# A change to a kernel

A Trainium2 kernel in raw Bass for eight cores. Each change is traced through the code before it is run; then its result is given, and at the end why.

## The inputs

From the reference program:

~~~python
D_MODEL = 1024
BATCH = 8
SEQ = 2048
DEPTH = 2
DEC_BATCH = 128
DEC_SEQ = 8
PAST_LEN = 16384
PAGE_SIZE = 128
MIX_WIDTH = D_MODEL
POOL_WIDTH = MIX_WIDTH // 2
CONV_WIDTH = MIX_WIDTH - POOL_WIDTH
POOL_WINDOWS = (2, 4, 8, 16)
N_POOL_GROUPS = len(POOL_WINDOWS)
POOL_GC = POOL_WIDTH // N_POOL_GROUPS
POOL_BUF = max(POOL_WINDOWS) - 1
CONV_K = 3
CONV_BUF = CONV_K - 1
N_CONV_HEADS = 8
D_FF = 4 * D_MODEL
PLE_DIM = 256
IN_COLS = POOL_WIDTH + 3 * CONV_WIDTH
EPS = 1e-6
kernel_name = "hybrid_pool_shortconv_decoder_step"
def setup_inputs(seed: int = 0) -> dict:
    key = jax.random.key(seed)
    ks = jax.random.split(key, 24)
    n = lambda k, s, sc=1.0: jax.random.normal(k, s, jnp.float32) * sc
    return {
        "x_prompt": n(ks[0], (BATCH, SEQ, D_MODEL)),
        "x_sample": n(ks[1], (DEC_BATCH, DEC_SEQ, D_MODEL)),
        "state_pool": n(ks[2], (DEPTH, DEC_BATCH, POOL_BUF, POOL_WIDTH)),
        "state_conv": n(ks[3], (DEPTH, DEC_BATCH, CONV_BUF, CONV_WIDTH)),
        "p_prompt": n(ks[4], (DEPTH, BATCH, SEQ, PLE_DIM)),
        "p_sample": n(ks[5], (DEPTH, DEC_BATCH, DEC_SEQ, PLE_DIM)),
        "norm_mix": 1.0 + n(ks[6], (DEPTH, D_MODEL), 0.05),
        "w_in": n(ks[7], (DEPTH, D_MODEL, IN_COLS), D_MODEL ** -0.5),
        "pool_w": n(ks[8], (DEPTH, N_POOL_GROUPS, POOL_GC, POOL_GC), POOL_GC ** -0.5),
        "pool_scale": 1.0 + n(ks[9], (DEPTH, POOL_WIDTH), 0.1),
        "conv_w": n(ks[10], (DEPTH, CONV_K, CONV_WIDTH), CONV_K ** -0.5),
        "conv_b": n(ks[11], (DEPTH, CONV_WIDTH), 0.02),
        "w_out": n(ks[12], (DEPTH, MIX_WIDTH, D_MODEL), MIX_WIDTH ** -0.5),
        "norm_mlp": 1.0 + n(ks[13], (DEPTH, D_MODEL), 0.05),
        "w_up": n(ks[14], (DEPTH, D_MODEL, D_FF), D_MODEL ** -0.5),
        "w_down": n(ks[15], (DEPTH, D_FF, D_MODEL), D_FF ** -0.5),
        "norm_ple": 1.0 + n(ks[16], (DEPTH, D_MODEL), 0.05),
        "w_ple_gate": n(ks[17], (DEPTH, D_MODEL, D_MODEL), D_MODEL ** -0.5),
        "w_ple_proj": n(ks[18], (DEPTH, PLE_DIM, D_MODEL), PLE_DIM ** -0.5),
        "norm_f": 1.0 + n(ks[19], (D_MODEL,), 0.05),
    }
~~~

## The kernel

This version passes the check below. Parts that the changes do not touch are left out, as marked.

~~~python
import numpy as np
from contextlib import ExitStack
import concourse.bass as bass
import concourse.mybir as mybir
from concourse.bass_utils import run_bass_kernel_spmd
F32 = mybir.dt.float32
BF16 = mybir.dt.bfloat16
AF = mybir.ActivationFunctionType
ALU = mybir.AluOpType
NCORES = 8
D = 1024
KT = 8
SEQ = 2048
NS = 128
NSEQ = 16
DSEQ = 8
DEPTH = 2
DFF = 4096
PLE = 256
EPS = 1e-6
POOL_BUF = 15
CONV_BUF = 2
HE = POOL_BUF + 1
ER = POOL_BUF + DSEQ
CR = CONV_BUF + DSEQ
TW = [512, 512, 512, 512, 128]
TOFF = [0, 512, 1024, 1536, 2048]
NTOK = SEQ + NS
NT = 5
SMP = 4
NSLOT = 9
V_NMIX, V_NMLP, V_NPLE, V_NF, V_PSC, V_CW, V_CB = 0, 16, 32, 48, 56, 64, 88
NVEC = 96
class Ch:
    def __init__(self, name):
        self.name = name
        self.count = 0
        self.sem = None
class Buf:
    __slots__ = ("w", "r", "arena")
    def __init__(self, arena=False):
        self.w = {}
        self.r = {}
        self.arena = arena
def _merge(dst, src):
    for c, v in src.items():
        if dst.get(c, 0) < v:
            dst[c] = v
class Prog:
    ENGS = ["pe", "act", "dve", "pool", "sp"]
    def __init__(self):
        self.engs = {n: Ch(n) for n in self.ENGS}
        self.progs = {n: [] for n in self.ENGS}
        self.waited = {n: {} for n in self.ENGS}
        self.chans = []
        self.barrier = {}
        self.arena_bufs = []
    def chan(self, name):
        c = Ch(name)
        self.chans.append(c)
        return c
    def abuf(self):
        b = Buf(arena=True)
        self.arena_bufs.append(b)
        return b
    def stage_barrier(self):
        for b in self.arena_bufs:
            _merge(self.barrier, b.w)
            _merge(self.barrier, b.r)
    def op(self, eng, fn, reads=(), writes=(), signal=True, chan=None):
        need = {}
        for b in reads:
            _merge(need, b.w)
        for b in writes:
            _merge(need, b.w)
            _merge(need, b.r)
            if b.arena:
                _merge(need, self.barrier)
        waits = []
        wd = self.waited[eng]
        pe_ch = self.engs["pe"]
        for c, v in need.items():
            if eng == "pe" and c is pe_ch:
                continue
            if wd.get(c, 0) < v:
                waits.append((c, v))
                wd[c] = v
        if chan is not None:
            chan.count += 16
            tok = {chan: chan.count}
            sig = (chan, 16)
        else:
            ch = self.engs[eng]
            tok = {ch: ch.count + 1}
            if signal:
                ch.count += 1
                sig = (ch, 1)
            else:
                sig = None
        self.progs[eng].append((waits, fn, sig))
        for b in reads:
            _merge(b.r, tok)
        for b in writes:
            b.w = dict(tok)
            b.r = {}
        return tok
class Agenda:
    def __init__(self):
        self.now = 0.0
        self.items = []
        self.n = 0
    def after(self, ahead, fn):
        self.n += 1
        self.items.append((self.now + ahead, self.n, fn))
    def advance(self, by):
        to = self.now + by
        while self.items:
            it = min(self.items, key=lambda z: (z[0], z[1]))
            if it[0] > to:
                break
            self.items.remove(it)
            self.now = it[0]
            it[2]()
        self.now = to
    def drain(self):
        while self.items:
            it = min(self.items, key=lambda z: (z[0], z[1]))
            self.items.remove(it)
            self.now = max(self.now, it[0])
            it[2]()
def build():
    nc = bass.Bass("TRN2", target_bir_lowering=False)
    dt_in = lambda name, shape: nc.dram_tensor(name, shape, F32, kind="ExternalInput").ap()
    dt_out = lambda name, shape: nc.dram_tensor(name, shape, F32, kind="ExternalOutput").ap()
# ... lines 135 to 153 left out
    P = Prog()
    A = Agenda()
    es = ExitStack()
    with es:
        sb = lambda name, shape, dt: es.enter_context(nc.sbuf_tensor(name, shape, dt))
        h = [sb(f"h{t}", [128, KT, TW[t]], F32) for t in range(NT)]
        xn = [sb(f"xn{t}", [128, KT, TW[t]], BF16) for t in range(NT)]
        fm_all = sb("fm", [128, KT * NTOK], BF16)
        fm = [fm_all[:, KT * TOFF[t]:KT * (TOFF[t] + TW[t])].rearrange("p (k n) -> p k n", k=KT) for t in range(NT)]
        ring = sb("ring", [128, NSLOT, KT * 256], BF16)
        pE = sb("pE", [128, 2176], F32)
# ... lines 165 to 167 left out
        EH = sb("EH", [128, 4, NSEQ * POOL_BUF], F32)
        CVH = sb("CVH", [128, DEPTH, 4, NSEQ * CONV_BUF], F32)
# ... lines 170 to 172 left out
        vec = sb("vec", [128, NVEC], F32)
        ones = sb("ones", [128, 128], BF16)
        invcnt = sb("invcnt", [128, 16], F32)
        pwb = sb("pwb", [128, 4, 128], BF16)
        sqs = sb("sqs", [128, KT, NS], BF16)
        arena = sb("arena", [128, 2600], F32)
        psum = [es.enter_context(nc.psum_tensor(f"ps{i}", [128, 512], F32)) for i in range(8)]
        af = lambda off, n: arena[:, off:off + n]
        E_T = [pE[:, i * 528:(i + 1) * 528] for i in range(4)]
        T_T = [af(0, 528), af(528, 528)]
        CV_T = [af(1056, 516), af(1572, 516)]
        Z_T = af(2088, 512)
        R_T = [af(0, 512), af(512, 512), af(1024, 512), af(1536, 512)]
        G_T = [af(0, 512), af(512, 512)]
        TMP_T = [af(1024, 512), af(1536, 512)]
        yt = [fm_all[:, i * 8192:(i + 1) * 8192].bitcast(F32).rearrange("p (k n) -> p k n", k=KT) for i in range(2)]
        hB = [[Buf() for _ in range(NT)] for _ in range(KT)]
        xnB = [[Buf() for _ in range(NT)] for _ in range(KT)]
        fmB = [[Buf() for _ in range(NT)] for _ in range(KT)]
        psB = [Buf() for _ in range(8)]
        slotB = [Buf() for _ in range(NSLOT)]
        lateB = [Buf() for _ in range(4)]
        by_col = [False] * NSLOT
        foldB = [Buf() for _ in range(4)]
        sqfB = [[Buf(), Buf()] for _ in range(3)]
        sqaB = [Buf() for _ in range(2)]
        sqf_free = [0, 1, 2]
        sq_bufs = [(sqf[:, i, :].bitcast(BF16)[:, j * 512:j * 512 + 512], sqfB[i][j:j + 1], i + 3 * j) for j in range(2) for i in range(3)]
        sq_bufs += [(fm[t][:, k, :], [fmB[k][t]], 6 + 2 * t + k) for t in (2, 3) for k in (2, 3)]
        sqsB = [Buf() for _ in range(KT)]
        EHB, vecB, onesB, invB, pwbB = [Buf() for _ in range(4)], Buf(), Buf(), Buf(), Buf()
        CVHB = [[Buf() for _ in range(4)] for _ in range(DEPTH)]
        carryEB = [Buf() for _ in range(4)]
        carryCVB = [Buf() for _ in range(4)]
        carrySB = [Buf() for _ in range(4)]
        EB = [P.abuf() for _ in range(4)]
        EhB = [P.abuf() for _ in range(4)]
        TB = [P.abuf() for _ in range(2)]
        CVB = [P.abuf() for _ in range(2)]
        CVhB = [P.abuf() for _ in range(2)]
        ZB = P.abuf()
        RB = [P.abuf() for _ in range(4)]
        GB = [P.abuf() for _ in range(2)]
        TMPB = [P.abuf() for _ in range(2)]
        pTB = P.abuf()
        ytB = [[Buf() for _ in range(KT)] for _ in range(2)]
        st = dict(bank=0, tmp=0, sq=0, sqa=0, norm=0, r=0, g=0, e=0, cv=0, x=0)
        reserved = set()
        def rot(key, n):
            i = st[key]
            st[key] = (i + 1) % n
            return i
        def next_bank():
            while True:
                b = rot("bank", 8)
                if b not in reserved:
                    return b
        ring_ch = [P.chan(f"ring{i}") for i in range(NSLOT)]
        late_ch = [P.chan(f"late{i}") for i in range(4)]
        x_ch = [P.chan(f"x{i}") for i in range(14)]
        misc_ch = [P.chan(f"mi{i}") for i in range(3)]
        eh_ch, pw_ch, p_ch = P.chan("eh"), P.chan("pw"), P.chan("p")
        st_ch = [P.chan(f"st{i}") for i in range(4)]
        y_ch = [P.chan(f"y{i}") for i in range(4)]
        def vcol(c):
            return vec[:, c:c + 1]
        wq = []
        for l in range(DEPTH):
            for half in range(2):
                wq += [w_in[l, part * 2 + half] for part in (0, 2, 3, 1)]
            wq += [w_out[l, i] for i in range(4)]
            for q in range(4):
                wq += [w_up[l, q * 4 + i] for i in range(4)] + [w_down[l, q * 4 + i] for i in range(4)]
            wq += [w_ple[l]] + [w_gate[l, i] for i in range(4)]
        ws = dict(issued=0, taken=0, free=[True] * NSLOT, slot={}, limit=4)
        w_in_at = {i for i, w in enumerate(wq) if w.shape[0] == 2}
        def first_blocks():
            for cc in range(2):
                for i in range(4):
                    o = slice(cc * KT * 128, (cc + 1) * KT * 128)
                    P.op("pool", lambda e, i=i, cc=cc, o=o: e.dma_start(out=ring[:, i, o], in_=wq[i][cc]),
                         reads=[hB[1][0]] if i + cc == 0 else [], writes=[lateB[i] if cc else slotB[i]], chan=(late_ch if cc else ring_ch)[i])
            for i in range(4):
                ws["slot"][i] = i
                ws["free"][i] = False
                by_col[i] = True
            ws["issued"] = 4
        def ws_pump():
            while ws["issued"] < min(ws["limit"], len(wq)) and any(ws["free"]):
                i = ws["issued"]
                s_ = ws["free"].index(True)
                ws["slot"][i] = s_
                by_col[s_] = i in w_in_at
                if by_col[s_]:
                    dst, src = ring[:, s_, :].rearrange("p (c n) -> p c n", c=2), wq[i].rearrange("c p n -> p c n")
                else:
                    dst, src = ring[:, s_, :], wq[i].rearrange("p a b -> p (a b)")
                P.op("pool", lambda e, dst=dst, src=src: e.dma_start(out=dst, in_=src),
                     writes=[slotB[s_]] + lateB[s_:s_ + 1], chan=ring_ch[s_])
                ws["free"][s_] = False
                ws["issued"] += 1
        def ws_more(limit):
            ws["limit"] = limit
            ws_pump()
        def ws_take():
            i = ws["taken"]
            ws["taken"] += 1
            assert i < ws["issued"], "weight block not yet issued"
            return ws["slot"][i]
        def ws_free(s_):
            ws["free"][s_] = True
            ws_pump()
        def wcol(s_, cc, k):
            o = (cc * KT + k) * 128 if by_col[s_] else k * 256 + cc * 128
            return ring[:, s_, o:o + 128]
        def mm(b, o, w, lhs, lB, rhs, rB, start, stop):
            P.op("pe", lambda e: e.matmul(psum[b][:, o:o + w], lhsT=lhs, rhs=rhs, start=start, stop=stop),
                 reads=lB + rB, writes=[psB[b]], signal=stop)
        held = set()
        xn_is = [None] * NT
        def sB(s_, cc):
            return [slotB[s_]] + (lateB[s_:s_ + 1] if cc else [])
        def proj(s_, cc, act, actB, t, want=None, also=(), part=None):
            assert want is None or xn_is[t] == want, "activations not yet normalized"
            lo, tw = part or (0, TW[t])
            b = next_bank()
            for k in range(KT):
                mm(b, 0, tw, wcol(s_, cc, k), sB(s_, cc) + list(also), act[t][:, k, lo:lo + tw], [actB[k][t]], k == 0, k == KT - 1)
            return b
        def step(t, n=KT, part=None):
            A.advance(n * ((part[1] if part else TW[t]) / 2400.0 + 0.0025))
        def load_x(t, parts=2, after=()):
            src = x_s if t == SMP else x_p[t]
            n = KT // parts
            for i in range(parts):
                ks = slice(i * n, i * n + n)
                P.op("sp", lambda e, src=src, t=t, ks=ks: e.dma_start(out=h[t][:, ks, :], in_=src[:, ks, :]),
                     reads=list(after), writes=[hB[k][t] for k in range(i * n, i * n + n)], chan=x_ch[rot("x", 14)])
        P.op("pool", lambda e: e.memset(ones[:], 1.0), writes=[onesB])
        P.op("act", lambda e: e.activation(out=sqs[:, 0, 0:1], in_=ones[:, 0:1], func=AF.Square), reads=[onesB], writes=[sqsB[0]])
        P.op("sp", lambda e: e.dma_start(out=vec[:], in_=vecs), writes=[vecB], chan=misc_ch[0])
        load_x(0, 4)
        for i in range(16):
            P.op("pool", lambda e, i=i: e.memset(invcnt[:, i:i + 1], 1.0 / (i + 1)), writes=[invB])
        first_blocks()
        load_x(SMP, 1, after=[slotB[3]])
        load_x(1, 4)
        P.op("sp", lambda e: e.dma_start(out=EH[:], in_=sp_in[0]), writes=EHB, chan=eh_ch)
        P.op("sp", lambda e: e.dma_start(out=CVH[:], in_=sc_in), writes=CVHB[0] + CVHB[1], chan=misc_ch[1])
        for t in range(2, 4):
            load_x(t)
        stage = fm_all[:, KT * TOFF[3] + 6 * 512:KT * TOFF[3] + 8 * 512].bitcast(F32)
        P.op("sp", lambda e: e.dma_start(out=stage, in_=pool_w[0].rearrange("p a b -> p (a b)")), writes=[fmB[6][3], fmB[7][3]], chan=pw_ch)
        class Norm:
            def __init__(self, t, gbase, dst, dstB, extra=(), gathered=False, part=None, head=None):
                self.t, self.gbase, self.dst, self.dstB, self.extra = t, gbase, dst, dstB, list(extra)
                self.lo, self.tw = part or (0, TW[t])
                self.head, self.waiting, self.rooted = head, [], False
                self.b = None
                self.done = 0
                self.gathered = gathered and t != SMP
            def square(self, k, eng="act"):
                t, lo, tw = self.t, self.lo, self.tw
                if t == SMP:
                    q = (sqs[:, k, :], [sqsB[k]], 20 + k)
                else:
                    q = self.buffer()
                assert q[2] not in held, "squares not yet summed"
                held.add(q[2])
                if eng == "act":
                    P.op("act", lambda e: e.activation(out=q[0][:, 0:tw], in_=h[t][:, k, lo:lo + tw], func=AF.Square),
                         reads=[hB[k][t]], writes=q[1])
                else:
                    P.op("dve", lambda e: e.tensor_tensor(out=q[0], in0=h[t][:, k, :], in1=h[t][:, k, :], op=ALU.mult),
                         reads=[hB[k][t]], writes=q[1])
                return q
            def buffer(self):
                if not self.gathered:
                    return sq_bufs[rot("sq", len(sq_bufs))]
                i = sqf_free.pop(0)
                return (sqf[:, i, :], sqfB[i], i)
            def gather(self, k, q):
                if k == 0:
                    self.acc = q
                    return None
                acc = self.acc
                o = acc
                if k == KT - 1:
                    i = rot("sqa", 2)
                    o = (sqa[:, i, :], [sqaB[i]], 30 + i)
                P.op("pool", lambda e: e.tensor_tensor(out=o[0], in0=acc[0], in1=q[0], op=ALU.add),
                     reads=acc[1] + q[1], writes=o[1])
                for z in [q] + ([acc] if k == KT - 1 else []):
                    held.discard(z[2])
                    sqf_free.append(z[2])
                return o
            def stat(self, q):
                tw = self.tw
                if self.b is None:
                    self.b = next_bank()
                    reserved.add(self.b)
                n = 1 if self.gathered else KT
                b, first, last = self.b, self.done == 0, self.done == n - 1
                held.discard(q[2])
                self.done += 1
                P.op("pe", lambda e: e.matmul(psum[b][:, 0:tw], lhsT=ones[:], rhs=q[0][:, 0:tw], start=first, stop=last),
                     reads=q[1] + [onesB], writes=[psB[b]])
                if last and self.head is None:
                    self.finish()
                return last
            def finish(self):
                self.ln()
                for n in self.waiting:
                    n.ln()
                self.exp()
                for n in self.waiting:
                    n.exp()
                self.rooted = True
            def ln(self):
                b, tw = self.b, self.tw
                P.op("act", lambda e: e.activation(out=psum[b][:, 0:tw], in_=psum[b][:, 0:tw], func=AF.Ln, scale=1.0 / D, bias=EPS),
                     reads=[psB[b]], writes=[psB[b]])
            def exp(self):
                b, tw = self.b, self.tw
                P.op("act", lambda e: e.activation(out=psum[b][:, 0:tw], in_=psum[b][:, 0:tw], func=AF.Exp, scale=-0.5),
                     reads=[psB[b]], writes=[psB[b]])
            def apply(self, k):
                t, lo, tw, b = self.t, self.lo, self.tw, self.b
                P.op("dve", lambda e: e.scalar_tensor_tensor(out=self.dst[:, k, lo:lo + tw], in0=h[t][:, k, lo:lo + tw], scalar=vcol(self.gbase + k),
                                                             in1=psum[b][:, 0:tw], op0=ALU.mult, op1=ALU.mult),
                     reads=[hB[k][t], psB[b], vecB], writes=[self.dstB[k]] + self.extra)
                if k == KT - 1:
                    A.after(9.0, lambda: reserved.discard(b))
                if k == KT - 1 and self.dst is xn[t]:
                    xn_is[t] = self.gbase
            def squares(self, lo=0, hi=KT):
                if lo == 0:
                    self.qs = []
                self.qs += [self.square(k) for k in range(lo, hi)]
            def sums(self, lo=0, hi=KT):
                for q in self.qs[lo:hi]:
                    self.stat(q)
            def applies(self):
                for k in range(KT):
                    self.apply(k)
            def whole(self, engs=("act", "dve"), fill=(0, 0, 0, 0)):
                for k in range(0, KT, 2):
                    qs = [self.square(k + i, engs[i]) for i in range(2)]
                    for q in qs:
                        self.stat(q)
                    warm(fill[k // 2])
                for k in range(KT):
                    self.apply(k)
            def follow(self, k, wait, lag, pace, then=None, gap=1.5, glag=8.7):
                def apply(i):
                    self.apply(i)
                    if i + 1 == KT and then is not None:
                        then()
                def square():
                    q = self.square(k)
                    if self.gathered:
                        A.after(0.3, lambda: add(q))
                    else:
                        A.after(lag, lambda: later(q))
                def add(q):
                    o = self.gather(k, q)
                    if k == KT - 1:
                        A.after(glag, lambda: later(o))
                def applies(gap):
                    for i in range(KT):
                        A.after(gap + i * pace, lambda i=i: apply(i))
                def later(q):
                    if self.stat(q):
                        if self.head is not None:
                            assert not self.head.rooted
                            self.head.waiting.append(self)
                            self.head_applies = applies
                            return
                        applies(gap)
                        for n in self.waiting:
                            n.head_applies(gap + KT * pace)
                A.after(wait, square)
        def to_xn(t, gbase, gathered=False):
            return Norm(t, gbase, xn[t], [xnB[k][t] for k in range(KT)], gathered=gathered)
        def warm(n):
            b = next_bank()
            for i in range(n):
                P.op("pe", lambda e: e.matmul(psum[b][:, 0:128], lhsT=ones[:], rhs=ones[:], start=True, stop=True),
                     reads=[onesB], writes=[psB[b]], signal=i == n - 1)
        def lead(slots, cc, t, order=None):
            banks = [next_bank() for _ in slots]
            for i, k in order or [(i, k) for k in range(KT) for i in range(len(slots))]:
                s_, b = slots[i], banks[i]
                mm(b, 0, TW[t], wcol(s_, cc, k), sB(s_, cc), xn[t][:, k, :], [xnB[k][t]], k == 0, k == KT - 1)
            return banks
        def arrival():
            order = []
            for k in range(KT):
                order += [(0, k), (1, k)]
                if k >= 2:
                    order += [(2, i) for i in (range(3) if k == 2 else [k])]
            return order + [(3, k) for k in range(KT)]
        def u_unit(l, s_, g, t, b=None):
            b_given = b
            smp = t == SMP
            tw = TW[t]
            i = rot("e", 4)
            E = E_T[i]
# ... lines 481 to 545 left out
        def conv_units(l, sc, sv, sbb, j, t, windows, b=None, b2=None, b3=None, defer=False):
# ... lines 547 to 550 left out
            CV = CV_T[i]
# ... lines 552 to 558 left out
            else:
                if t == 0:
                    P.op("pool", lambda e: e.memset(CV[:, 0:CONV_BUF], 0.0), writes=[CVhB[i]])
                else:
                    P.op("pool", lambda e: e.tensor_copy(out=CV[:, 0:CONV_BUF], in_=carryCV[:, j, :]), reads=[carryCVB[j]], writes=[CVhB[i]])
                n = CONV_BUF + tw
                tok = lambda T, o: T[:, o:o + tw]
                flat = lambda T: T
            if b is None:
                b = proj(sc, j % 2, xn, xnB, t, V_NMIX + l * 8)
            P.op("act", lambda e: e.activation(out=tok(CV, CONV_BUF), in_=flat(psum[b][:, 0:tw]), func=AF.Copy), reads=[psB[b]], writes=[CVB[i]])
            if b_given is None:
                step(t)
            if b2 is None:
                b2 = proj(sv, j % 2, xn, xnB, t, V_NMIX + l * 8)
            P.op("dve", lambda e: e.tensor_tensor(out=tok(CV, CONV_BUF), in0=tok(CV, CONV_BUF), in1=flat(psum[b2][:, 0:tw]), op=ALU.mult),
                 reads=[CVB[i], psB[b2]], writes=[CVB[i]])
            if smp:
                P.op("pool", lambda e: e.tensor_copy(out=hist, in_=cv3[:, :, DSEQ:CR]), reads=[CVB[i]], writes=[CVHB[l][j]])
            else:
                P.op("pool", lambda e: e.tensor_copy(out=carryCV[:, j, :], in_=CV[:, tw:tw + CONV_BUF]), reads=[CVB[i]], writes=[carryCVB[j]])
            m = n - CONV_BUF
            cw = V_CW + l * 12 + j
            def z_first():
                P.op("act", lambda e: e.activation(out=Z_T[:, 0:m], in_=CV[:, 2:n], func=AF.Identity, scale=vcol(cw + 8), bias=vcol(V_CB + l * 4 + j)),
                     reads=[CVB[i], CVhB[i], vecB], writes=[ZB])
            if not defer:
                z_first()
                windows()
            if b3 is None:
                step(t)
                b3 = proj(sbb, j % 2, xn, xnB, t)
                step(t)
            def z_rest():
                for o in (1, 0):
                    P.op("dve", lambda e, o=o: e.scalar_tensor_tensor(out=Z_T[:, 0:m], in0=CV[:, o:o + m], scalar=vcol(cw + 4 * o), in1=Z_T[:, 0:m],
                                                                      op0=ALU.mult, op1=ALU.add),
                         reads=[CVB[i], CVhB[i], vecB, ZB], writes=[ZB])
                P.op("dve", lambda e: e.tensor_tensor(out=flat(fm[t][:, 4 + j, :]), in0=tok(Z_T, 0), in1=flat(psum[b3][:, 0:tw]), op=ALU.mult),
                     reads=[ZB, psB[b3]], writes=[fmB[4 + j][t]])
            if defer:
                reserved.add(b3)
                return [z_first, windows, z_rest, lambda: reserved.discard(b3)]
            z_rest()
        def in_proj(l):
            for half in range(2):
                su, sc, sv, sb_ = [ws_take() for _ in range(4)]
                gs = [2 * half, 2 * half + 1]
                groups = [[0, SMP], [1], [2], [3]] if l == 0 else [[0], [1, SMP], [2], [3]]
                if l == 0 and half == 0:
                    groups = []
                    slots = (su, sc, sv, sb_)
                    warm(56)
                    to_xn(0, V_NMIX).whole(fill=(8, 8, 8, 30))
                    banks = lead(slots, 0, 0, arrival())
                    conv_units(l, sc, sv, sb_, 0, 0, u_unit(l, su, 0, 0, banks[0]), *banks[1:])
                    nm_s, nm = to_xn(SMP, V_NMIX), to_xn(1, V_NMIX)
                    def between(norm, win, squares):
                        if squares:
                            norm.sums()
                        norm.applies()
                        win()
                    u_unit(l, su, 1, 0)()
                    nm_s.squares()
                    conv_units(l, sc, sv, sb_, 1, 0, lambda: between(nm_s, lambda: None, True))
                    nm.squares(0, 4)
                    late = conv_units(l, sc, sv, sb_, 0, SMP, u_unit(l, su, 0, SMP), defer=True)
                    nm.squares(4, 8)
                    nm.sums(0, 4)
                    late += conv_units(l, sc, sv, sb_, 1, SMP, u_unit(l, su, 1, SMP), defer=True)
                    nm.sums(4, 8)
                    warm(24)
                    nm.applies()
                    for t in (1, 2, 3):
                        nm = to_xn(t + 1, V_NMIX) if t < 3 else None
                        if nm:
                            nm.squares()
                        banks = lead(slots, 0, t)
                        if t == 1:
# ... lines 638 to 642 left out
                        win = u_unit(l, su, 1, t)
                        if nm:
                            nm.sums()
                            conv_units(l, sc, sv, sb_, 1, t, lambda: between(nm, win, False))
                        else:
                            conv_units(l, sc, sv, sb_, 1, t, win)
# ... lines 649 to 652 left out
                    st["sq"] = 0
                for grp in groups:
                    if half == 1 and grp == [2]:
                        fold(l)
                    for g in gs:
# ... lines 658 to 669 left out
        def scale_pool_w_first():
            scale_pool_w(0, stage, [fmB[6][3], fmB[7][3]])
        def scale_pool_w(l, src, srcB):
            for g in range(4):
                P.op("dve", lambda e, g=g: e.tensor_scalar(out=pwb[:, g, :], in0=src[:, g * 128:(g + 1) * 128], scalar1=vcol(V_PSC + l * 4 + g), scalar2=0.5 if g == 0 else 1.0, op0=ALU.mult, op1=ALU.mult),
                     reads=srcB + [vecB], writes=[pwbB])
        def load_pool_w(l):
            P.op("sp", lambda e: e.dma_start(out=Z_T, in_=pool_w[l].rearrange("p a b -> p (a b)")), writes=[ZB], chan=pw_ch)
            scale_pool_w(l, Z_T, [ZB])
        def fold(l):
            so[:] = [ws_take() for _ in range(4)]
            def fold_mm(i):
                s_ = so[i]
                for gp in range(2):
                    b = next_bank()
                    for gg in range(2):
                        g = 2 * gp + gg
                        P.op("pe", lambda e, b=b, g=g, gg=gg: e.matmul(psum[b][:, gg * 256:gg * 256 + 256], lhsT=pwb[:, g, :], rhs=ring[:, s_, g * 256:g * 256 + 256], start=True, stop=True),
                             reads=[pwbB, slotB[s_]], writes=[psB[b]], signal=(gg == 1))
                    P.op("act", lambda e, b=b, gp=gp: e.activation(out=ring[:, s_, gp * 512:gp * 512 + 512], in_=psum[b][:], func=AF.Copy),
                         reads=[psB[b]], writes=[foldB[i]])
            for i in range(4):
                A.after(2.0 + 2.5 * i, lambda i=i: fold_mm(i))
        def res_unit(s_, cc, c, t, also=()):
            b = proj(s_, cc, fm, fmB, t, also=also)
            tw = TW[t]
            P.op("dve", lambda e: e.tensor_tensor(out=h[t][:, c, :], in0=h[t][:, c, :], in1=psum[b][:, 0:tw], op=ALU.add),
                 reads=[psB[b], hB[c][t]], writes=[hB[c][t]])
        def res_tiles(slots, gbase, folded, pace3=0.6):
            for grp in ([0, SMP], [1], [2], [3]):
                nms = [(t, to_xn(t, gbase, True)) for t in grp]
                for c in range(KT):
                    for t, nm in nms:
                        res_unit(slots[c // 2], c % 2, c, t, [foldB[c // 2]] if folded else [])
                        nm.follow(c, 0.0, 5.0, pace3 if t == 3 else 1.0)
                        step(t)
                    if grp == [3] and c % 2:
                        ws_free(slots[c // 2])
        def up_unit(l, s_, cc, c, t):
            b = proj(s_, cc, xn, xnB, t, V_NMLP + l * 8)
            tw = TW[t]
            i = rot("r", 4)
            P.op("act", lambda e: e.activation(out=R_T[i][:, 0:tw], in_=psum[b][:, 0:tw], func=AF.Relu), reads=[psB[b]], writes=[RB[i]])
            P.op("dve", lambda e: e.tensor_tensor(out=fm[t][:, c, :], in0=R_T[i][:, 0:tw], in1=R_T[i][:, 0:tw], op=ALU.mult),
                 reads=[RB[i]], writes=[fmB[c][t]])
            step(t)
        def gate_unit(l, s_, cc, sp_, c, t, part=None, on_pool=False):
            lo, tw = part or (0, TW[t])
            b1 = proj(s_, cc, xn, xnB, t, V_NPLE + l * 8, part=part)
            b2 = next_bank()
            for kk in range(2):
                mm(b2, 0, tw, ring[:, sp_, kk * D + c * 128:kk * D + c * 128 + 128], [slotB[sp_]],
                   pT[:, kk, TOFF[t] + lo:TOFF[t] + lo + tw], [pTB], kk == 0, kk == 1)
            i = rot("g", 2)
            P.op("act", lambda e: e.activation(out=G_T[i][:, 0:tw], in_=psum[b1][:, 0:tw], func=AF.Sigmoid), reads=[psB[b1]], writes=[GB[i]])
            if on_pool:
                j = rot("tmp", 2)
                tmp, tmpB, eng = TMP_T[j][:, 0:tw], TMPB[j], "pool"
            else:
                tmp, tmpB, eng = psum[b2][:, 0:tw], psB[b2], "dve"
            P.op("dve", lambda e: e.tensor_tensor(out=tmp, in0=G_T[i][:, 0:tw], in1=psum[b2][:, 0:tw], op=ALU.mult),
                 reads=[GB[i], psB[b2]], writes=[tmpB])
            P.op(eng, lambda e: e.tensor_tensor(out=h[t][:, c, lo:lo + tw], in0=h[t][:, c, lo:lo + tw], in1=tmp, op=ALU.add),
                 reads=[tmpB, hB[c][t]], writes=[hB[c][t]])
        def store_y(t):
            i = t % 2
            dst = y_s if t == SMP else y_p[t]
            tw = TW[t]
            for hf in range(2):
                ks = slice(hf * 4, hf * 4 + 4)
                P.op("sp", lambda e, ks=ks: e.dma_start(out=dst[:, ks, :], in_=yt[i][:, ks, 0:tw]),
                     reads=ytB[i][ks], chan=y_ch[2 * i + hf])
        def final_norm(t, head):
            return Norm(t, V_NF, yt[t % 2], ytB[t % 2], extra=[fmB[k][t2] for k in range(KT) for t2 in range(NT)] if t < 2 else (), gathered=t < 3)
        def gate_follow(nm, t, c, last):
            if not last:
                nm.follow(c, 3.0, 4.5, 0.9 if t == SMP else 2.4 if t == 3 else 2.0, gap=10.0 if t == 3 else 1.5)
            else:
                nm.follow(c, 3.0, 4.5, 0.9 if t in (3, SMP) else 2.0, lambda: store_y(t))
        for l in range(DEPTH):
            P.stage_barrier()
            in_proj(l)
            res_tiles(list(so), V_NMLP + l * 8, True)
            P.stage_barrier()
            P.op("pool", lambda e, l=l: e.dma_start(out=pT, in_=p_in[l]), writes=[pTB], chan=p_ch)
            for q in range(4):
                su = [ws_take() for _ in range(4)]
                if q == 0:
                    for wv in ([0, SMP, 1], [2], [3]):
                        for c in range(4):
                            for t in wv:
                                up_unit(l, su[c // 2], c % 2, c, t)
                    ws_free(su[0])
                    ws_free(su[1])
                    su = su[2:]
                for i, s_ in enumerate(su):
                    for cc in range(2):
                        for t in range(NT):
                            up_unit(l, s_, cc, 2 * i + cc + (4 if q == 0 else 0), t)
                    ws_free(s_)
                sd = [ws_take() for _ in range(4)]
                if q == 2 and l + 1 < DEPTH:
                    load_pool_w(l + 1)
                if q < 3:
                    for i, s_ in enumerate(sd):
                        for cc in range(2):
                            for t in range(NT):
                                res_unit(s_, cc, 2 * i + cc, t)
                                step(t)
                        ws_free(s_)
                else:
                    res_tiles(sd, V_NPLE + l * 8, False, 1.7)
            sp_ = ws_take()
            sg = [ws_take() for _ in range(4)]
            last = l == DEPTH - 1
            woven = [(0, c) for c in range(4)] + [u for c in range(4, KT) for u in ((SMP, 2 * c - 8), (SMP, 2 * c - 7), (0, c))]
            paired = [(0, c) for c in range(4)] + [u for c in range(4, KT) for u in ((SMP, 2 * c - 8), (SMP, 2 * c - 7), (0, c))]
            solo = lambda t: [(t, c) for c in range(KT)]
            for seq in [solo(t) for t in range(NT)] if last else [paired] + [solo(t) for t in (1, 2, 3)]:
                nms = {}
                for t in sorted(set(t for t, _ in seq)):
                    head = nms.get(0)
                    if last:
                        nms[t] = final_norm(t, head)
                    else:
                        nms[t] = Norm(t, V_NMIX + (l + 1) * 8, xn[t], [xnB[k][t] for k in range(KT)], gathered=True, head=head)
                for t, c in seq:
                    gate_unit(l, sg[c // 2], c % 2, sp_, c, t, None, t != SMP and c % 2 == 0)
                    gate_follow(nms[t], t, c, last)
                    step(t, 10)
                    if c % 2 and t == (SMP if last else 3):
                        ws_free(sg[c // 2])
            ws_free(sp_)
        A.drain()
        assert ws["taken"] == len(wq) and ws["issued"] == len(wq), (ws["taken"], ws["issued"], len(wq))
        final_waits = [(c, c.count) for c in st_ch + y_ch if c.count > 0]
        all_ch = list(P.engs.values()) + P.chans
        for c in all_ch:
            c.sem = es.enter_context(nc.semaphore(c.name))
        block = es.enter_context(nc.Block())
        def replay(name, e, tail=()):
            for waits, fn, sig in P.progs[name]:
                for c, v in waits:
                    e.wait_ge(c.sem, v)
                ins = fn(e)
                if sig is not None:
                    ins.then_inc(sig[0].sem, sig[1])
            for c, v in tail:
                e.wait_ge(c.sem, v)
        @block.tensor
        def _(e):
            replay("pe", e)
        @block.scalar
        def _(e):
            replay("act", e)
        @block.vector
        def _(e):
            replay("dve", e)
        @block.gpsimd
        def _(e):
            replay("pool", e)
        @block.sync
        def _(e):
            replay("sp", e, tail=final_waits)
    return nc
_NC = None
def kernel(x_prompt, x_sample, state_pool, state_conv, p_prompt, p_sample,
# ... lines 837 to 840 left out
    if _NC is None:
        _NC = build()
# ... lines 843 to 847 left out
    def blocks(w):
        w = f(w)
        l, kk, n = w.shape
        w = w.reshape(l, kk // 1024, KT, 128, n // 256, 256)
        return f(w.transpose(0, 1, 4, 3, 2, 5).reshape(l, kk // 1024 * (n // 256), 128, KT, 256))
# ... lines 853 to 870 left out
    R = res.results
# ... lines 872 to 881 left out
~~~

## The check

Each version is built for the chip and then run in the instruction-level simulator with its race detector on. The run must end, and the outputs must be finite and agree with the reference within bounds. A version can fail by a data race, a semaphore race, a deadlock, NaN or inf, wrong values, a read of memory that it has not written, or a refusal by the build. The simulator fills memory that was never written with NaN and refuses most reads of bytes that still belong to an earlier tile. The race detector takes semaphore waits and drains, with what follows from them, as order. Queue order serves between TensorE's matmuls and transposes, except in the row-tile case below; on another engine it does not order a compute instruction's write after an earlier compute instruction's read, whatever the distance. It also counts as data races, when nothing orders them, two engines on one PSUM bank and 32-partition quadrant, reads included; two matmuls from different row tiles of one tiling mode into one bank and quadrant; and two Pool instructions in which different Q7 cores both read or both write the same 16 partitions, the cores being counted from each operand's start partition. A wait on an engine's compute instruction covers its earlier compute instructions. Most reads of SBUF or PSUM bytes last written under another tensor's name are refused, padding included.

## Change 1, to the kernel above

~~~diff
--- before.py
+++ after.py
@@ -186,6 +186,7 @@
         G_T = [af(0, 512), af(512, 512)]
         TMP_T = [af(1024, 512), af(1536, 512)]
         yt = [fm_all[:, i * 8192:(i + 1) * 8192].bitcast(F32).rearrange("p (k n) -> p k n", k=KT) for i in range(2)]
+        yt.append(xn[0][:, 0:4, :].rearrange("p k n -> p (k n)").bitcast(F32).rearrange("p (k n) -> p k n", k=KT))
         hB = [[Buf() for _ in range(NT)] for _ in range(KT)]
         xnB = [[Buf() for _ in range(NT)] for _ in range(KT)]
         fmB = [[Buf() for _ in range(NT)] for _ in range(KT)]
@@ -215,7 +216,7 @@
         GB = [P.abuf() for _ in range(2)]
         TMPB = [P.abuf() for _ in range(2)]
         pTB = P.abuf()
-        ytB = [[Buf() for _ in range(KT)] for _ in range(2)]
+        ytB = [[Buf() for _ in range(KT)] for _ in range(3)]
         st = dict(bank=0, tmp=0, sq=0, sqa=0, norm=0, r=0, g=0, e=0, cv=0, x=0)
         reserved = set()
         def rot(key, n):
@@ -233,7 +234,7 @@
         misc_ch = [P.chan(f"mi{i}") for i in range(3)]
         eh_ch, pw_ch, p_ch = P.chan("eh"), P.chan("pw"), P.chan("p")
         st_ch = [P.chan(f"st{i}") for i in range(4)]
-        y_ch = [P.chan(f"y{i}") for i in range(4)]
+        y_ch = [P.chan(f"y{i}") for i in range(10)]
         def vcol(c):
             return vec[:, c:c + 1]
         wq = []
@@ -327,7 +328,7 @@
             def __init__(self, t, gbase, dst, dstB, extra=(), gathered=False, part=None, head=None):
                 self.t, self.gbase, self.dst, self.dstB, self.extra = t, gbase, dst, dstB, list(extra)
                 self.lo, self.tw = part or (0, TW[t])
-                self.head, self.waiting, self.rooted = head, [], False
+                self.head, self.waiting, self.rooted, self.ending = head, [], False, False
                 self.b = None
                 self.done = 0
                 self.gathered = gathered and t != SMP
@@ -396,7 +397,16 @@
                 b, tw = self.b, self.tw
                 P.op("act", lambda e: e.activation(out=psum[b][:, 0:tw], in_=psum[b][:, 0:tw], func=AF.Exp, scale=-0.5),
                      reads=[psB[b]], writes=[psB[b]])
+                if self.ending:
+                    P.op("act", lambda e: e.activation(out=Z_T, in_=psum[b][:], func=AF.Copy), reads=[psB[b]], writes=[ZB])
+                    self.share()
+            def share(self):
+                for k in (5, 6):
+                    P.op("pool", lambda e, k=k: e.tensor_tensor(out=self.dst[:, k, :], in0=h[3][:, k, :], in1=Z_T, op=ALU.mult),
+                         reads=[hB[k][3], ZB], writes=[self.dstB[k]])
             def apply(self, k):
+                if self.ending and k in (5, 6):
+                    return
                 t, lo, tw, b = self.t, self.lo, self.tw, self.b
                 P.op("dve", lambda e: e.scalar_tensor_tensor(out=self.dst[:, k, lo:lo + tw], in0=h[t][:, k, lo:lo + tw], scalar=vcol(self.gbase + k),
                                                              in1=psum[b][:, 0:tw], op0=ALU.mult, op1=ALU.mult),
@@ -430,6 +440,9 @@
                         then()
                 def square():
                     q = self.square(k)
+                    if self.ending and k in (5, 6):
+                        P.op("act", lambda e: e.activation(out=h[3][:, k, :], in_=h[3][:, k, :], func=AF.Identity, scale=vcol(self.gbase + k)),
+                             reads=[hB[k][3], vecB], writes=[hB[k][3]])
                     if self.gathered:
                         A.after(0.3, lambda: add(q))
                     else:
@@ -604,7 +617,7 @@
             for half in range(2):
                 su, sc, sv, sb_ = [ws_take() for _ in range(4)]
                 gs = [2 * half, 2 * half + 1]
-                groups = [[0, SMP], [1], [2], [3]] if l == 0 else [[0], [1, SMP], [2], [3]]
+                groups = [[0, SMP], [1], [2], [3]]
                 if l == 0 and half == 0:
                     groups = []
                     slots = (su, sc, sv, sb_)
@@ -732,20 +745,26 @@
             P.op(eng, lambda e: e.tensor_tensor(out=h[t][:, c, lo:lo + tw], in0=h[t][:, c, lo:lo + tw], in1=tmp, op=ALU.add),
                  reads=[tmpB, hB[c][t]], writes=[hB[c][t]])
         def store_y(t):
-            i = t % 2
+            i = 2 if t == SMP else t % 2
             dst = y_s if t == SMP else y_p[t]
-            tw = TW[t]
-            for hf in range(2):
-                ks = slice(hf * 4, hf * 4 + 4)
-                P.op("sp", lambda e, ks=ks: e.dma_start(out=dst[:, ks, :], in_=yt[i][:, ks, 0:tw]),
-                     reads=ytB[i][ks], chan=y_ch[2 * i + hf])
+            n = 2 if t == 3 else 4
+            for lo in range(0, KT, n):
+                ks = slice(lo, lo + n)
+                P.op("sp", lambda e, ks=ks: e.dma_start(out=dst[:, ks, :], in_=yt[i][:, ks, 0:TW[t]]),
+                     reads=ytB[i][ks], chan=y_ch[2 * t + lo // n])
         def final_norm(t, head):
-            return Norm(t, V_NF, yt[t % 2], ytB[t % 2], extra=[fmB[k][t2] for k in range(KT) for t2 in range(NT)] if t < 2 else (), gathered=t < 3)
+            i = 2 if t == SMP else t % 2
+            extra = [xnB[k][0] for k in range(KT)] if t == SMP else [fmB[k][t2] for k in range(KT) for t2 in range(NT)] if t < 2 else ()
+            nm = Norm(t, V_NF, yt[i], ytB[i], extra=extra, gathered=t < 3, head=head)
+            nm.ending = t == 3
+            return nm
         def gate_follow(nm, t, c, last):
             if not last:
-                nm.follow(c, 3.0, 4.5, 0.9 if t == SMP else 2.4 if t == 3 else 2.0, gap=10.0 if t == 3 else 1.5)
+                nm.follow(c, 3.0, 4.5, 0.9 if t == SMP else 2.0)
             else:
-                nm.follow(c, 3.0, 4.5, 0.9 if t in (3, SMP) else 2.0, lambda: store_y(t))
+                nm.follow(c, 3.0, 4.5, 0.5 if t == SMP else 1.0, lambda: store_y(t), glag=6.0)
+                if t == 3 and c == KT - 1:
+                    P.op("act", lambda e: e.activation(out=sqs[:, 0, 0:1], in_=ones[:, 0:1], func=AF.Ln), reads=[onesB], writes=[sqsB[0]])
         for l in range(DEPTH):
             P.stage_barrier()
             in_proj(l)
@@ -783,9 +802,9 @@
             sg = [ws_take() for _ in range(4)]
             last = l == DEPTH - 1
             woven = [(0, c) for c in range(4)] + [u for c in range(4, KT) for u in ((SMP, 2 * c - 8), (SMP, 2 * c - 7), (0, c))]
-            paired = [(0, c) for c in range(4)] + [u for c in range(4, KT) for u in ((SMP, 2 * c - 8), (SMP, 2 * c - 7), (0, c))]
+            paired = [(t, c) for c in range(KT) for t in (0, SMP)]
             solo = lambda t: [(t, c) for c in range(KT)]
-            for seq in [solo(t) for t in range(NT)] if last else [paired] + [solo(t) for t in (1, 2, 3)]:
+            for seq in ([woven] if last else [paired]) + [solo(t) for t in (1, 2, 3)]:
                 nms = {}
                 for t in sorted(set(t for t, _ in seq)):
                     head = nms.get(0)
@@ -794,10 +813,10 @@
                     else:
                         nms[t] = Norm(t, V_NMIX + (l + 1) * 8, xn[t], [xnB[k][t] for k in range(KT)], gathered=True, head=head)
                 for t, c in seq:
-                    gate_unit(l, sg[c // 2], c % 2, sp_, c, t, None, t != SMP and c % 2 == 0)
+                    gate_unit(l, sg[c // 2], c % 2, sp_, c, t, None, t != SMP and c % 2 == 0 and not (last and t == 3 and c == 6))
                     gate_follow(nms[t], t, c, last)
                     step(t, 10)
-                    if c % 2 and t == (SMP if last else 3):
+                    if c % 2 and t == 3:
                         ws_free(sg[c // 2])
             ws_free(sp_)
         A.drain()
~~~

### Trace

1. Hunks in order.
- `yt[2]`: an fp32 view of `xn[0][:, 0:4, :]`.
- `ytB` grows to 3 rows, `y_ch` to 10 channels, and an `ending` flag is added.
- `exp`: for tile 3, ACT copies the bank to `Z_T`; `share` has Pool write `dst` k=5,6; `apply` skips k=5,6.
- `square`: ACT scales `h[3][:, k]` in place for k=5,6.
- `in_proj`: layer 1 groups become `[0, SMP], [1], [2], [3]`.
- `store_y` and `final_norm`: new indices, channels, `extra`, `head`.
- `gate_follow`: new timings, and a dummy `Ln` into `sqs[:, 0, 0:1]`.
- Gate order: `paired` for layer 0, `woven` for layer 1, a changed `on_pool`, and `ws_free` at t == 3.

2. Shapes. `xn[0][:, 0:4, :]` is 2048 bf16, or 1024 fp32, so [128, 8, 128], which matches `TW[SMP]`. Channels `2*t + lo//n`: t=0 gives 0,1; t=1 gives 2,3; t=2 gives 4,5; t=3 (n=2) gives 6..9; SMP gives 8,9. Channels 8 and 9 are shared by SMP and tile 3. Can a wait be met by different increments? Reads of `ytB[2]` record y8=16, but no later write of `ytB[2]` exists, so nothing waits for 16. The only wait is the tail at 32, which needs both DMAs complete. This closes.

3. `yt[2]` against readers of `xn[0]`. SMP's applies write `extra = xnB[k][0]`, so they wait on the PE reads recorded so far. They must be recorded after the last tile-0 projection. With `head` set they are scheduled from tile 0's `later`, which follows `(0, 7)`, the last `woven` unit. The non-final matmuls of `mm` carry token count+1, met by the `stop` matmul, and the Trainium skill's TensorE page says matmuls complete in program order. The store reads the bytes under the name `xn0`, as written. The order holds.

4. The asserts `not self.head.rooted`. A tile unit steps 10·(512/2400+0.0025)=2.158, an SMP unit 0.558. In `woven`, with `(SMP,7)` at T, its `later` runs at T+7.5. Tile 0's runs at T+0.558+3.3+6.0=T+9.86, so SMP is waiting first. In `paired`, with `(0,7)` at T, the head's runs at T+12.0 and SMP's at T+9.66. Neither assert fires.

5. `sqf_free` has 3 buffers. Squares come at least 2.158 apart and each `gather` runs 0.3 later, so the accumulator plus one buffer are held. Both are returned at k=7 before the next tile's k=0. For `sqa`, each stat comes 6 to 8.7 after its gather and a tile lasts 21.6, so two slots suffice.

6. The layer 0 to layer 1 boundary and `xn_is`. Let T0 be the moment `(0,7)` of `paired` is issued. The head's `later` is at T0+12 and its applies at T0+13.5+2i, ending at T0+27.5. SMP's start at gap 17.5 and end at T0+35.8. Tiles 1 to 3 take a further 65, so `xn[0]` and `xn[SMP]` are ready when `in_proj(1)` starts with `[0, SMP]`.
Tile 3 has `(3,7)` at T and `in_proj` starting at T+2.16. Its last apply is at T+12+1.5+14=T+27.5, where it was T+41 before. Group `[3]` comes after three groups of about eight projections of 1.73 each, roughly T+48. The group loop body is left out (lines 658 to 669), so this count is approximate; the deadline moved earlier.
Tile 2's applies end at its `(2,7)`+27.5, about T+6, also earlier than group `[2]`.

7. Reserved banks. A bank is held from stat to last apply+9. In the last layer tile 0 holds T+9.9 to T+27.4 and SMP holds from about T onwards. Tile 3 is ungathered and reserves early. At most about four are reserved, so `next_bank` always finds one. `apply(7)` is not skipped, so the `discard` is still scheduled.

8. Tile 3 squares use `sq_bufs`, which is built with `fm[2]` and `fm[3]` k=2,3, overlapping `yt`. `yt[0]` is elements 0..8191 (`fm0`, `fm1`) and `yt[1]` is 8192..16383 (`fm2`, `fm3`). Does a square overwrite `yt[1]` while tile 1's store reads it? `sq_bufs` is built with 10 entries: indices 0 to 5 are `sqf` halves and 6 to 9 are `fm`. `st["sq"] = 0` is set in `in_proj(0)`. After that every `to_xn` and gate norm is gathered or SMP, and neither rotates `sq`.
With the pointer at 0 and all 10 entries still in the list, tile 3's eight squares would take indices 0..7. Then k=6,7 would write `fm[2][:, 2]` and `fm[2][:, 3]`, bf16 elements 9216..10239, which is exactly `yt[1][:, 1, :]`. They would declare only `fmB[2][2]` and `fmB[3][2]`.

9. Ordering of those writes against `store_y(1)`, which reads `ytB[1]` on y2. The squares would wait on tile 1's applies through `extra`, but not on y2 directly. Transitively, nothing on ACT waits on y2 before that point. The DVE applies of tile 3, which do wait on y2, come after all the squares. In the old code the same assignment would hold: tile 3 was ungathered (`gathered=t < 3`), with `yt[1]` stored on `y_ch[2]`. What would order it there? Before tile 3, tile 2's applies wait on `ytB[0]` readers, which were y0 and y1 only. SMP came after tile 3.

10. This count disagrees with a passing kernel, so it needs resolving. The indices `i + 3*j` give 0..5, with `sqfB[i][j:j+1]`. Lines 649 to 652 before `st["sq"] = 0` are left out, and the reset may be conditional or followed by scheduled squares. Another possibility is the race detector's transitive order: the Pool weight DMAs and SP's queue carry no y2 wait.
A check of DMA order closes part of it. Tile 2's store is issued by SP after tile 1's, but issue does not imply completion. The printed lines give no closing wait in either version, and the change leaves this access pattern the same. One new effect is that tile 1's store is issued earlier, by the shorter `glag` and pace.

11. The next possible hazard on those bytes is tile 3's `apply(1)`, which writes `yt[1][:, 1]` with `extra=()`, while PE's stats would read the squares there if step 8's count holds. The apply reads `psB[b]` after `Exp`, which follows the last stat, so it is ordered. Pool's `share` reads `ZB`, written after `Exp`, and writes `ytB[1][5]` and `[6]`, waiting on y3. This holds.

12. The bank during the ending. The ACT copy records a read in `psB[b].r`. The DVE applies have `reads=[hB, psB[b], vecB]`, and `op` merges only `b.w` for reads. `psB[b].w` is the `Exp` token, n. The copy is token n+1, and `apply(0)` waits for ACT ≥ n only. Does DVE wait on a later ACT token? `hB[0][3].w` is Pool's gate add, from earlier. `ytB[1][0]` gives DVE and y2 tokens. After the copy ACT has no further instruction that DVE waits on. So ACT reads `psum[b][:]` on all quadrants while DVE reads the same bank, with no order between them. The Trainium skill's PSUM page lists a ScalarE read against a VectorE read on one bank and quadrant as a collision, and the check counts it as a data race.

13. Remaining items.
- The in-place scale of `h[3]` writes `hB`, so it waits on the square's own token, and `share` waits on the scale.
- `Z_T` was last used by `load_pool_w(1)` and is tracked through `ZB` and the barrier.
- Ln(1)=0 is finite, and the write waits on the `sqsB[0]` readers.
- `ws_free` at t == 3 follows the last use of each slot.
- The Pool operands are all SBUF and start at partition 0, which is legal.

14. Weighing. The unordered ACT copy and DVE applies on tile 3's norm bank are certain on every schedule. The overlap of step 8, if real, is also a data race. No build refusal was found. The forecast is a data race.

Verdict before the run: it fails with a data race (chance of passing: 7 in 100).

### Result

The version failed with a data race.

~~~text
PsumBankConflict: PSUM bank conflict (core 0): DVE READ(ps2) and the earlier Activation READ(ps2) both use PSUM bank 2, partitions 0-31, and nothing orders them: the earlier instruction is Activation instruction #887 and engine DVE is only synchronized with Activation instructions through #886.
Prior Instruction I-12348 : ACT Activation out=[dt.float32@arena_set+2088:[[2600, 128], [1, 512]]] in=[dt.float32@ps2_set:[[512, 128], [1, 512]], 0, 1, 0] func=ActivationFunctionType.Copy  update:S[act]++1
Current Instruction I-15608 : DVE TensorScalarPtr out=[dt.float32@fm_set+4096:[[8704, 128], [1, 512]]] in=[dt.float32@h3_set:[[4096, 128], [1, 512]], dt.float32@vec_set+48:[[96, 128], [1, 1]], dt.float32@ps2_set:[[512, 128], [1, 512]]] op0=AluOpType.mult reverse0=False op1=AluOpType.mult reverse1=False apply_transpose=False is_tensor_scalar_addr=False is_scalar_tensor_tensor=True is_tensor_tensor_scan=False negate_second_output=False  update:S[dve]++1
~~~

## Trying a fix

Step 12 found this. DVE's apply reads `ps2` knowing Activation only through #886, the `Exp`, while the copy into `Z_T` is #887. The bank's write token must include the copy, so that every apply waits for it before reading.

~~~diff
--- before.py
+++ after.py
@@ -399,5 +399,5 @@
                      reads=[psB[b]], writes=[psB[b]])
                 if self.ending:
-                    P.op("act", lambda e: e.activation(out=Z_T, in_=psum[b][:], func=AF.Copy), reads=[psB[b]], writes=[ZB])
+                    P.op("act", lambda e: e.activation(out=Z_T, in_=psum[b][:], func=AF.Copy), reads=[psB[b]], writes=[ZB, psB[b]])
                     self.share()
             def share(self):
~~~

Listing `psB[b]` as written makes the copy's token the one that each DVE apply merges, so DVE starts on the bank after the copy. Pool's `share` already waits for `ZB`, and no cycle arises, because the copy needs only `Exp`. No space is added. The chief risk is the possible overlap of step 8 between tile 3's squares and tile 1's store, but those squares come before the reported pair and the passing kernel has the same assignment. Chance of passing: 85 in 100.

The patched version passed the check.

The pass confirms the forecast: naming the bank as written makes tile 3's applies wait for the copy, which cures the fault (the patched version was not run on a chip). Only the overlap of the copy with those applies is given up, and it was the collision itself. The run reports nothing on the squares and the store of step 8. The copy needs more than `Exp`: it also waits for the earlier uses of `Z_T`, through `ZB` and the barrier, but all of those are recorded before it, so there is still no cycle. No second place with this slip is printed.

## Why change 1 failed

The rule comes from the check and from the Trainium skill's page PSUM — Partial Sum Buffer: two engines on one bank and quadrant collide, reads included. Before the change the in-place `Exp` was ScalarE's last access to the bank, so the wait on it covered everything. A chip would be harmed where the reads overlap: that page reports status 1004 and mostly wrong read data.

The trace in hindsight. Step 12 decided it, and its order of tokens holds.

Step 5: "a tile lasts 21.6" is false; 8·2.158 = 17.3. Step 6: "a further 65" is false; 3·17.3 = 51.8, which still ends after T0+35.8. Also in step 6, "T+41 before" is false; 12 + 10 + 7·2.4 gives T+38.8. Its "about T+6" for tile 2 is false too; `(2,7)` comes 17.3 before `(3,7)`, so 27.5 - 17.3 gives T+10.2, still ahead of group `[2]` by the trace's own count. Step 13: "`Z_T` was last used by `load_pool_w(1)`" is false; that load runs in layer 0, and the `conv_units` of `in_proj(1)` use `Z_T` after it, also tracked through `ZB`.

Steps 8 to 10 suspected tile 3's squares overwriting `yt[1]` during `store_y(1)`, and looked to the left-out lines around `st["sq"] = 0` for an answer. The patched version reported no race there, and none was possible: a left-out line just before `st["sq"] = 0`, `del sq_bufs[6:]`, leaves only the six `sqf` halves, so tile 3's squares never write `yt[1]`. Step 6's T+48 was an estimate over left-out lines.

To carry over. When a change adds a second engine's read of a PSUM bank and quadrant under a tracker that orders reads only after writes, check that waits order the new read against each of the other engine's accesses there, either before it or after it.
